# A change to a kernel

A Trainium2 kernel in Tile. Each change is traced through the code before it is run; then its result is given, and at the end why.

## The inputs

From the reference program:

~~~python
D_MODEL = 2048
BATCH = 1
SEQ = 512
DEPTH = 1
A_HEADS = 16
A_KV_HEADS = 4
A_HEAD_DIM = 64
A_GROUP = A_HEADS // A_KV_HEADS
WINDOW = 128
A_BLOCK = 128
A_Q_WIDTH = A_HEADS * A_HEAD_DIM
A_KV_WIDTH = A_KV_HEADS * A_HEAD_DIM
N_BUCKETS = 32
MAX_DISTANCE = 128
B_HEADS = 4
B_KEY_DIM = 128
B_VAL_DIM = 256
B_QK_WIDTH = B_HEADS * B_KEY_DIM
B_V_WIDTH = B_HEADS * B_VAL_DIM
B_GATE_RANK = 16
B_GATE_TAU = 16.0
B_CHUNK = 64
D_FF = -(-(8 * D_MODEL) // (3 * 256)) * 256
EPS = 1e-6
NEG_INF = -1e30
IN_SPLITS = (A_Q_WIDTH, A_KV_WIDTH, A_KV_WIDTH,
             B_QK_WIDTH, B_QK_WIDTH, B_V_WIDTH, B_GATE_RANK, B_V_WIDTH,
             D_MODEL, D_MODEL)
IN_WIDTH = sum(IN_SPLITS)
kernel_name = "hybrid_swa_sink_gla_gated_merge"
_drawn_inputs = setup_inputs
def setup_inputs(seed: int = 0) -> dict:
    key = jax.random.key(seed)
    ks = jax.random.split(key, 20)
    L = DEPTH
    def w(k, shape, fan_in):
        return jax.random.normal(k, shape, jnp.float32) * (fan_in ** -0.5)
    def gain(k, shape):
        return 1.0 + 0.02 * jax.random.normal(k, shape, jnp.float32)
    return {
        "x": jax.random.normal(ks[0], (BATCH, SEQ, D_MODEL), jnp.float32),
        "norm_mix_g": gain(ks[1], (L, D_MODEL)),
        "w_in": w(ks[2], (L, D_MODEL, IN_WIDTH), D_MODEL),
        "sinks": 0.5 * jax.random.normal(ks[3], (L, A_HEADS), jnp.float32),
        "rel_bias": 0.5 * jax.random.normal(ks[4], (N_BUCKETS, A_HEADS), jnp.float32),
        "w_gate_up": w(ks[5], (L, B_GATE_RANK, B_QK_WIDTH), B_GATE_RANK),
        "b_gate": 0.1 * jax.random.normal(ks[6], (L, B_QK_WIDTH), jnp.float32),
        "gla_norm_g": gain(ks[7], (L, B_VAL_DIM)),
        "w_proj_a": w(ks[8], (L, A_Q_WIDTH, D_MODEL), A_Q_WIDTH),
        "w_proj_b": w(ks[9], (L, B_V_WIDTH, D_MODEL), B_V_WIDTH),
        "w_out": w(ks[10], (L, D_MODEL, D_MODEL), D_MODEL),
        "norm_ffn_g": gain(ks[11], (L, D_MODEL)),
        "w_ffn_gate": w(ks[12], (L, D_MODEL, D_FF), D_MODEL),
        "w_ffn_up": w(ks[13], (L, D_MODEL, D_FF), D_MODEL),
        "w_ffn_down": w(ks[14], (L, D_FF, D_MODEL), D_FF),
        "norm_final_g": gain(ks[15], (D_MODEL,)),
    }
def setup_inputs(seed=0):
    import zlib
    import numpy as np
    out = dict(_drawn_inputs(seed))
    spreads = {}
    factors = {'norm_mix_g': 3.677,
     'sinks': 64.0,
     'b_gate': 3.666,
     'gla_norm_g': 8.0,
     'norm_ffn_g': 12.559,
     'norm_final_g': 7.537}
    for name, (base, spread) in spreads.items():
        noise = np.random.default_rng([zlib.crc32(name.encode()), seed]).standard_normal(out[name].shape)
        drawn = base * np.exp(spread * noise) if base else spread * noise
        out[name] = __import__('jax').numpy.asarray(drawn.astype(out[name].dtype))
    for name, factor in factors.items():
        out[name] = (out[name] * factor).astype(out[name].dtype)
    return out
~~~

## The kernel

This version passes the check below. Parts that the changes do not touch are left out, as marked.

~~~python
# ... lines 1 to 5 stand in the diff
from concourse import mybir
from concourse.masks import make_identity
from concourse._compat import with_exitstack
F32 = mybir.dt.float32
F32R = mybir.dt.float32r
U8 = mybir.dt.uint8
AF = mybir.ActivationFunctionType
ALU = mybir.AluOpType
AX = mybir.AxisListType
P = 128
D = 2048
T = 512
KD = D // P
NT = T // P
A_HEADS, A_KV, HD = 16, 4, 64
WINDOW = 128
N_BUCKETS, MAX_DISTANCE = 32, 128
B_HEADS, DK, DV, CHUNK = 4, 128, 256, 64
NCH = T // CHUNK
RANK = 16
TAU = 16.0
FF = 5632
NB = FF // T
EPS = 1e-6
NEG_INF = -1e30
QA0 = 0
KA0 = QA0 + A_HEADS * HD
VA0 = KA0 + A_KV * HD
QB0 = VA0 + A_KV * HD
KB0 = QB0 + B_HEADS * DK
VB0 = KB0 + B_HEADS * DK
GL0 = VB0 + B_HEADS * DV
OG0 = GL0 + RANK
# ... lines 39 to 45 stand in the diff
    outside = np.full((A_HEADS, TLEN), NEG_INF, np.float32)
    for t in range(TLEN):
        dist = 255 - t
        if 0 <= dist < WINDOW:
            if dist < max_exact:
                bucket = dist
            else:
                bucket = max_exact + int(
                    math.log(dist / max_exact)
                    / math.log(MAX_DISTANCE / max_exact)
                    * (N_BUCKETS - max_exact)
                )
                bucket = min(bucket, N_BUCKETS - 1)
            onehot[bucket, t] = 1.0
# ... lines 60 to 94 stand in the diff
    DRAM = bass.MemoryType.DRAM
    const = ctx.enter_context(tc.tile_pool(name="const", bufs=1))
    wpool = ctx.enter_context(tc.tile_pool(name="wpool", bufs=2))
    tpool = ctx.enter_context(tc.tile_pool(name="tpool", bufs=N_SLOTS))
    small = ctx.enter_context(tc.tile_pool(name="small", bufs=4))
    psm = ctx.enter_context(tc.tile_pool(name="psm", bufs=4, space=PSUM))
    psa = ctx.enter_context(tc.tile_pool(name="psa", bufs=4, space=PSUM))
    dram = ctx.enter_context(tc.tile_pool(name="dram", bufs=1, space=DRAM))
    def slot(name, dtype=F32):
        return tpool.tile([P, T], dtype, tag="t", name=name)
    def mm_bank(name):
# ... lines 106 to 154 stand in the diff
        nc.vector.tensor_scalar(
            out=ms, in0=ssq, scalar1=1.0 / n, scalar2=EPS, op0=ALU.mult, op1=ALU.add
        )
# ... lines 158 to 175 stand in the diff
                rhs=ones[:, 0:1],
# ... lines 177 to 244 stand in the diff
    nc.sync.dma_start(rbt, rel_bias)
    outm = slot("outm")
    nc.sync.dma_start(outm[0:A_HEADS, 0:TLEN], outside)
    ps_rb = aux_bank("ps_rb")
    nc.tensor.matmul(
        ps_rb[0:A_HEADS, 0:TLEN], lhsT=rbt, rhs=oh[0:N_BUCKETS, 0:TLEN], start=True, stop=True
# ... lines 251 to 263 left out
    for m in range(2):
        kf = slot(f"kf_{m}")
        nc.vector.tensor_tensor(out=kf, in0=kv_banks[m], in1=rb1, op=ALU.mult)
        for half in range(2):
            g = 2 * m + half
            rows = slice(half * HD, (half + 1) * HD)
# ... lines 270 to 278 left out
    for m in range(2):
        vf = slot(f"vf_{m}")
        nc.vector.tensor_tensor(out=vf, in0=kv_banks[2 + m], in1=rb1, op=ALU.mult)
        bank = aux_bank(f"ps_v_{m}")
# ... lines 283 to 286 left out
        for n in range(NT):
            src = bank[:, n * P : (n + 1) * P].rearrange("p (g d) -> p g d", g=2)
            hi = vst[n][:, 2 * m : 2 * m + 2, 0, :]
            nc.scalar.copy(hi, src)
            nc.vector.tensor_tensor(
                out=vst[n][:, 2 * m : 2 * m + 2, 1, :],
                in0=src,
                in1=hi.bitcast(F32),
# ... lines 295 to 301 stand in the diff
        mx = small.tile([P, 4], F32, tag="mx", name=f"mx_{g}_{n}")
        den = small.tile([P, 4], F32, tag="den", name=f"den_{g}_{n}")
        ss = []
        for hp in range(2):
            ps = aux_bank(f"ps_s_{g}_{n}_{hp}").rearrange("p (h k) -> p h k", h=2)
            for hh in range(2):
                q = qs[2 * hp + hh][:, n * P : (n + 1) * P]
                nc.tensor.matmul(ps[:, hh, 0:nk], lhsT=q, rhs=kh[g][:, keys], start=True, stop=False)
                nc.tensor.matmul(ps[:, hh, 0:nk], lhsT=q, rhs=kl[g][:, keys], start=False, stop=True)
# ... lines 311 to 325 left out
        for h in range(4):
            s = ss[h // 2][:, h % 2, 0:nk]
            nc.scalar.activation(
                s, s, AF.Exp, bias=nmx[:, h : h + 1], accum_out=den[:, h : h + 1]
            )
        rden = small.tile([P, 4], F32, tag="rden", name=f"rden_{g}_{n}")
        nc.vector.tensor_tensor(out=den, in0=den, in1=es, op=ALU.add)
        nc.vector.reciprocal(rden, den)
# ... lines 334 to 339 stand in the diff
            for h in range(4):
                nc.tensor.transpose(
                    out=bank[:, h * P : (h + 1) * P],
                    in_=ss[h // 2][:, h % 2, kb * P : (kb + 1) * P],
                    identity=ident,
                )
            ph = slot(f"ph_{g}_{n}_{kb}", F32R)
            pl = slot(f"pl_{g}_{n}_{kb}", F32R)
            split(ph, pl, bank)
            pTs.append((ph, pl))
        po = aux_bank(f"ps_o_{g}_{n}")
        for i, (ph, pl) in enumerate(pTs):
            v = vst[n - len(pTs) + 1 + i][:, g, :, :].rearrange("p s d -> p (s d)")
            nc.tensor.matmul(po, lhsT=v, rhs=ph, start=(i == 0), stop=False)
            nc.tensor.matmul(po, lhsT=v, rhs=pl, start=False, stop=(i == len(pTs) - 1))
        part = slot(f"part_{g}_{n}")
        nc.scalar.copy(part[0:HD], po[HD:P])
        for h in range(4):
            nc.vector.tensor_tensor(
                out=oA[2 * g + h // 2][(h % 2) * HD : (h % 2 + 1) * HD, n * P : (n + 1) * P],
                in0=po[0:HD, h * P : (h + 1) * P],
# ... lines 361 to 366 stand in the diff
            b = slot(f"bias_{g}_{hp}").rearrange("p (h k) -> p h k", h=2)
            h0 = 4 * g + 2 * hp
            src = bass.AP(
                bias_d.tensor,
                bias_d.offset + h0 * P * TLEN + (P - 1),
                [[TLEN - 1, P], [P * TLEN, 2], [1, 2 * P]],
# ... lines 373 to 379 stand in the diff
            nc.vector.tensor_tensor(out=qf, in0=banks[m], in1=rb1, op=ALU.mult)
            for half in range(2):
                rows = slice(half * HD, (half + 1) * HD)
                other = slice((1 - half) * HD, (2 - half) * HD)
                q = slot(f"q_{g}_{m}_{half}", F32R)
                nc.scalar.activation(q[rows], qf[rows], AF.Copy, scale=HD**-0.5)
                nc.vector.scalar_tensor_tensor(
                    out=q[other],
                    in0=qf[rows],
                    scalar=HD**-0.5,
                    in1=q[rows].bitcast(F32),
                    op0=ALU.mult,
                    op1=ALU.subtract,
# ... lines 393 to 469 stand in the diff
        az = slot(f"az_{h}")
        nc.scalar.activation(az, ps_z, AF.Abs, bias=bcol)
        nc.scalar.activation(az, az, AF.Exp, scale=-1.0)
        nc.scalar.activation(az, az, AF.Ln, bias=1.0)
        lg = slot(f"lg_{h}")
        nc.vector.tensor_scalar(
            out=lg, in0=ps_z, scalar1=bcol, scalar2=0.0, op0=ALU.add, op1=ALU.min
        )
        nc.vector.tensor_tensor(out=lg, in0=lg, in1=az, op=ALU.subtract)
        b = slot(f"b_{h}")
# ... lines 480 to 564 stand in the diff
            s2 = slot(f"obsq_{h}_{m}")
            nc.scalar.activation(s2, o, AF.Square)
            if sq is None:
# ... lines 568 to 594 stand in the diff
            hs.append(slot(f"{name}h_{i}", F32R))
# ... lines 596 to 639 stand in the diff
                in0=hT,
                scalar=gcol,
                in1=zh[m].bitcast(F32),
                op0=ALU.mult,
                op1=ALU.subtract,
            )
            if m == 0:
                nc.scalar.activation(hsq, hT, AF.Square)
            else:
# ... lines 649 to 681 stand in the diff
                fh.append(slot(f"fh_{blk}_{pair}_{m}", F32R))
# ... lines 683 to 761 stand in the diff
~~~

## The check

Each version is built for the chip and then run in the instruction-level simulator with its race detector on. The run must end, and the outputs must be finite and agree with the reference within bounds. A version can fail by a data race, a semaphore race, a deadlock, NaN or inf, wrong values, a read of memory that it has not written, or a refusal by the build. The simulator fills memory that was never written with NaN and refuses most reads of bytes that still belong to an earlier tile. Tile gives a tile its slot at its first write; tiles of one tag take their slots in the order in which the code first writes them, while other ready work may be reordered; a deadlock over slots is found when the kernel is built.

## Change 1, to the kernel above

~~~diff
--- before.py
+++ after.py
@@ -1,5 +1,6 @@
 import math
 from contextlib import ExitStack
+from functools import partial
 import numpy as np
 import concourse.bass as bass
 import concourse.tile as tile
@@ -39,7 +40,8 @@
 GA0 = OG0 + B_HEADS * DV
 GB0 = GA0 + D
 TLEN = 383
-N_SLOTS = 70
+N_SLOTS = 73
+CW = 2048
 def shape_constants():
     max_exact = N_BUCKETS // 2
     onehot = np.zeros((N_BUCKETS, TLEN), np.float32)
@@ -60,35 +62,68 @@
             outside[:, t] = 0.0
     s = np.arange(P)[:, None]
     c = np.arange(T)[None, :] % P
-    causal = ((s // CHUNK == c // CHUNK) & (s <= c)).astype(np.float32)
+    seen = ((s // CHUNK == c // CHUNK) & (s <= c)) | (s // CHUNK < c // CHUNK)
     carry = np.ones((P, T), np.float32)
     carry[:, ::CHUNK] = 0.0
-    return {"onehot": onehot, "outside": outside, "causal": causal, "carry": carry}
+    return {"onehot": onehot, "outside": outside, "seen": seen.astype(np.float32), "carry": carry}
+def weight_pieces(w_in, w_proj_a, w_proj_b, w_out, w_ffn_gate, w_ffn_up, w_ffn_down):
+    pieces = []
+    def cut(w, r0, c0, nk, cols):
+        block = w[r0 : r0 + nk * P, c0 : c0 + cols].reshape(nk, P, cols)
+        pieces.append(block.transpose(1, 0, 2).reshape(P, CW))
+    def pair(w, c0):
+        for r0 in range(0, w.shape[0], 8 * P):
+            cut(w, r0, c0, 8, 2 * P)
+    def wide(w, c0):
+        for r0 in range(0, w.shape[0], T):
+            cut(w, r0, c0, 4, T)
+    wide(w_in, KA0)
+    for g in range(A_KV):
+        pair(w_in, QA0 + g * 2 * P)
+    for c in range(2):
+        wide(w_in, VB0 + c * T)
+        pair(w_in, QB0 + c * 2 * P)
+        pair(w_in, KB0 + c * 2 * P)
+        for h in (2 * c, 2 * c + 1):
+            pair(w_in, OG0 + h * DV)
+    for gate, w in ((GA0, w_proj_a), (GB0, w_proj_b)):
+        for m0 in range(0, KD, 2):
+            pair(w_in, gate + m0 * P)
+            pair(w, m0 * P)
+    for m0 in range(0, KD, 2):
+        pair(w_out, m0 * P)
+    def up(blk):
+        for c0 in (blk * T, blk * T + 2 * P):
+            pair(w_ffn_gate, c0)
+            pair(w_ffn_up, c0)
+    up(0)
+    for blk in range(NB):
+        if blk + 1 < NB:
+            up(blk + 1)
+        for _ in range(2 if blk == NB - 1 else 1):
+            for dq in range(4):
+                cut(w_ffn_down, blk * T, dq * T, 4, T)
+    return np.stack(pieces)
 @with_exitstack
 def hybrid_layer(
     ctx: ExitStack,
     tc: tile.TileContext,
-    x: bass.AP,
-    norm_mix_g: bass.AP,
-    w_in: bass.AP,
+    xT: bass.AP,
+    g_mix: bass.AP,
+    pieces: bass.AP,
+    w_low: bass.AP,
     sinks: bass.AP,
     rel_bias: bass.AP,
     w_gate_up: bass.AP,
     b_gate: bass.AP,
     gla_norm_g: bass.AP,
-    w_proj_a: bass.AP,
-    w_proj_b: bass.AP,
-    w_out: bass.AP,
-    norm_ffn_g: bass.AP,
-    w_ffn_gate: bass.AP,
-    w_ffn_up: bass.AP,
-    w_ffn_down: bass.AP,
-    norm_final_g: bass.AP,
+    g_ffn: bass.AP,
+    g_final: bass.AP,
     onehot: bass.AP,
     outside: bass.AP,
-    causal: bass.AP,
+    seen: bass.AP,
     carry: bass.AP,
-    out: bass.AP,
+    outT: bass.AP,
 ):
     nc = tc.nc
     PSUM = bass.MemoryType.PSUM
@@ -106,49 +141,58 @@
         return psm.tile([P, T], F32, tag="mm", name=name)
     def aux_bank(name):
         return psa.tile([P, T], F32, tag="aux", name=name)
+    def const_from(src, name):
+        t = const.tile(list(src.shape), F32, name=name)
+        nc.sync.dma_start(t, src)
+        return t
+    g_mix_sb = const_from(g_mix, "g_mix_sb")
     ident = const.tile([P, P], F32, name="ident")
     make_identity(nc, ident)
     ones = const.tile([P, P], F32, name="ones")
     nc.vector.memset(ones, 1.0)
     halves = const.tile([P, 4], F32, name="halves")
     nc.vector.memset(halves, -0.5)
-    g_mix = const.tile([P, KD], F32, name="g_mix")
-    with nc.allow_non_contiguous_dma(reason="a gain per partition"):
-        nc.sync.dma_start(g_mix, norm_mix_g[0].rearrange("(k p) -> p k", p=P))
+    mA_d = dram.tile([KD, P, T], F32, name="mA_d")
+    bias_d = dram.tile([A_HEADS, P, TLEN], F32, name="bias_d")
     def split(dst_hi, dst_lo, src):
         nc.scalar.copy(dst_hi, src)
         nc.vector.tensor_tensor(out=dst_lo, in0=src, in1=dst_hi.bitcast(F32), op=ALU.subtract)
-    def load_w(src, ko, cols, name):
-        wf = wpool.tile([P, ko, cols], F32, tag="wf", name=f"wf_{name}")
-        nc.sync.dma_start(wf, src.rearrange("(k p) c -> p k c", p=P))
-        wh = wpool.tile([P, ko, cols], F32R, tag="wh", name=f"wh_{name}")
-        wl = wpool.tile([P, ko, cols], F32R, tag="wl", name=f"wl_{name}")
-        split(wh, wl, wf)
-        return wh, wl
+    n_pieces = pieces.shape[0]
+    ahead = []
+    def load_piece(i):
+        wf = wpool.tile([P, CW], F32, tag="wf", name=f"wf_{i}", bufs=3)
+        wh = wpool.tile([P, CW], F32R, tag="wh", name=f"wh_{i}")
+        wl = wf.bitcast(F32R)
+        if i:
+            nc.sync.dma_start(wf, pieces[i])
+            split(wh, wl, wf)
+        ahead.append((wf, wh, wl))
+    taken = [0]
+    side = []
+    def next_piece(cols, steps=1):
+        i = taken[0]
+        taken[0] += 1
+        if i + 1 < n_pieces:
+            load_piece(i + 1)
+        _, wh, wl = ahead[i]
+        for _ in range(steps):
+            if side:
+                side.pop(0)()
+        return (t.rearrange("p (k c) -> p k c", c=cols) for t in (wh, wl))
     def mm3(ps, ah, al, bh, bl, first, last):
         nc.tensor.matmul(ps, lhsT=ah, rhs=bh, start=first, stop=False)
         nc.tensor.matmul(ps, lhsT=ah, rhs=bl, start=False, stop=False)
         nc.tensor.matmul(ps, lhsT=al, rhs=bh, start=False, stop=last)
-    def project(w, col, rows, rh, rl, name, width=2):
-        nk = rows // P
-        per = 2048 // (P * width)
-        banks = [mm_bank(f"ps_{name}_{m}") for m in range(width)]
-        for k0 in range(0, nk, per):
-            wh, wl = load_w(
-                w[k0 * P : (k0 + per) * P, col : col + P * width], per, P * width, f"{name}_{k0}"
-            )
-            for m in range(width):
-                for j in range(per):
+    def project(rh, rl, name):
+        nk = len(rh)
+        banks = [mm_bank(f"ps_{name}_{m}") for m in range(2)]
+        for k0 in range(0, nk, 8):
+            wh, wl = next_piece(2 * P)
+            for m in range(2):
+                cols = slice(m * P, (m + 1) * P)
+                for j in range(8):
                     k = k0 + j
-                    mm3(
-                        banks[m],
-                        wh[:, j, m * P : (m + 1) * P],
-                        wl[:, j, m * P : (m + 1) * P],
-                        rh[k],
-                        rl[k],
-                        k == 0,
-                        k == nk - 1,
-                    )
+                    mm3(banks[m], wh[:, j, cols], wl[:, j, cols], rh[k], rl[k], k == 0, k == nk - 1)
         return banks
     def inv_rms(ssq, n, name, cols=4):
         ms = small.tile([P, cols], F32, tag="ms", name=f"ms_{name}")
@@ -158,18 +202,18 @@
         r = small.tile([P, cols], F32, tag="rstd", name=f"rstd_{name}")
         nc.gpsimd.tensor_tensor(out=r, in0=ms, in1=halves[:, :cols], op=ALU.pow)
         return r
-    def across(r, name):
+    def across(r, name, cols=4):
         bank = aux_bank(f"ps_b_{name}")
-        for tt in range(NT):
+        for tt in range(cols):
             diag = small.tile([P, P], F32, tag="diag", name=f"diag_{name}_{tt}")
             nc.vector.tensor_scalar_mul(diag, ident, r[:, tt : tt + 1])
             nc.tensor.matmul(
                 bank[:, tt * P : (tt + 1) * P], lhsT=ones, rhs=diag, start=True, stop=True
             )
         return bank
-    def token_sums(sq, name):
+    def token_sums(sq, name, cols=4):
         bank = aux_bank(f"ps_s_{name}")
-        for tt in range(NT):
+        for tt in range(cols):
             nc.tensor.matmul(
                 bank[:, tt : tt + 1],
                 lhsT=sq[:, tt * P : (tt + 1) * P],
@@ -177,68 +221,54 @@
                 start=True,
                 stop=True,
             )
-        return bank[:, 0:NT]
-    xT_d = dram.tile([KD, P, T], F32, name="xT_d")
-    mA_d = dram.tile([KD, P, T], F32, name="mA_d")
-    h_d = dram.tile([T, D], F32, name="h_d")
-    bias_d = dram.tile([A_HEADS, P, TLEN], F32, name="bias_d")
-    uh = [None] * KD
-    ul = [None] * KD
-    ssq = const.tile([P, NT, NT], F32, name="ssq")
+        return bank[:, 0:cols]
+    uh, ul = [], []
+    ssq = const.tile([P, T], F32, name="ssq")
     kv_banks = [mm_bank(f"ps_kv_{m}") for m in range(4)]
+    load_piece(0)
     for c in range(4):
-        xa = []
-        for tt in range(NT):
-            xt = slot(f"x_{c}_{tt}")
-            nc.sync.dma_start(xt, x[0, tt * P : (tt + 1) * P, c * T : (c + 1) * T])
-            xa.append(xt)
-        wh, wl = load_w(w_in[0, c * T : (c + 1) * T, KA0 : KA0 + T], 4, T, f"kv_{c}")
+        if c:
+            wh, wl = next_piece(T)
         for j in range(4):
             k = 4 * c + j
-            bank = aux_bank(f"ps_x_{k}")
-            for tt in range(NT):
-                nc.tensor.transpose(
-                    out=bank[:, tt * P : (tt + 1) * P],
-                    in_=xa[tt][:, j * P : (j + 1) * P],
-                    identity=ident,
-                )
-            uh[k] = slot(f"uh_{k}", F32R)
-            ul[k] = slot(f"ul_{k}", F32R)
-            nc.scalar.activation(uh[k], bank, AF.Copy, scale=g_mix[:, k : k + 1])
+            xt = slot(f"x_{k}")
+            nc.sync.dma_start(xt, xT[k])
+            if c == 0:
+                piece = slice(j * T, (j + 1) * T)
+                wf0, wh0, wl0 = (t[:, piece] for t in ahead[0])
+                nc.sync.dma_start(wf0, pieces[0][:, piece])
+                split(wh0, wl0, wf0)
+            uh.append(slot(f"uh_{k}", F32R))
+            ul.append(slot(f"ul_{k}", F32R))
+            gcol = g_mix_sb[:, k : k + 1]
+            nc.scalar.activation(uh[k], xt, AF.Copy, scale=gcol)
             nc.vector.scalar_tensor_tensor(
                 out=ul[k],
-                in0=bank,
-                scalar=g_mix[:, k : k + 1],
+                in0=xt,
+                scalar=gcol,
                 in1=uh[k].bitcast(F32),
                 op0=ALU.mult,
                 op1=ALU.subtract,
             )
-            xT = slot(f"xT_{k}")
-            nc.scalar.copy(xT, bank)
-            nc.sync.dma_start(xT_d[k], xT)
-        for tt in range(NT):
-            sq = slot(f"xsq_{c}_{tt}")
-            nc.scalar.activation(sq, xa[tt], AF.Square, accum_out=ssq[:, tt, c : c + 1])
+            if k == 0:
+                nc.scalar.activation(ssq, xt, AF.Square)
+            else:
+                sq = slot(f"xsq_{k}")
+                nc.scalar.activation(sq, xt, AF.Square)
+                nc.vector.tensor_tensor(out=ssq, in0=ssq, in1=sq, op=ALU.add)
+        if c == 0:
+            wh, wl = next_piece(T)
         for j in range(4):
             k = 4 * c + j
             for m in range(4):
-                mm3(
-                    kv_banks[m],
-                    wh[:, j, m * P : (m + 1) * P],
-                    wl[:, j, m * P : (m + 1) * P],
-                    uh[k],
-                    ul[k],
-                    k == 0,
-                    k == KD - 1,
-                )
-    ssum = small.tile([P, NT], F32, tag="ssum", name="ssum")
-    nc.vector.tensor_reduce(out=ssum, in_=ssq, axis=AX.X, op=ALU.add)
+                cols = slice(m * P, (m + 1) * P)
+                mm3(kv_banks[m], wh[:, j, cols], wl[:, j, cols], uh[k], ul[k], k == 0, k == KD - 1)
     rstd1 = const.tile([P, NT], F32, name="rstd1")
-    nc.vector.tensor_copy(rstd1, inv_rms(ssum, D, "mix"))
+    nc.vector.tensor_copy(rstd1, inv_rms(token_sums(ssq, "mix"), D, "mix"))
     rb1 = const.tile([P, T], F32, name="rb1")
     nc.vector.tensor_copy(rb1, across(rstd1, "mix"))
     sink_b = const.tile([P, A_HEADS], F32, name="sink_b")
-    nc.sync.dma_start(sink_b, sinks[0:1, :].to_broadcast([P, A_HEADS]))
+    nc.sync.dma_start(sink_b, sinks.to_broadcast([P, A_HEADS]))
     oh = slot("oh")
     nc.sync.dma_start(oh[0:N_BUCKETS, 0:TLEN], onehot)
     rbt = small.tile([N_BUCKETS, A_HEADS], F32, tag="rbt", name="rbt", bufs=1)
@@ -295,7 +325,7 @@
                 op=ALU.subtract,
             )
     oA = [slot(f"oA_{j}") for j in range(A_HEADS // 2)]
-    def attention_block(g, n, qs, bias):
+    def attention_weights(g, n, qs, bias, held):
         lo = 0 if n else P
         keys = slice((n - 1) * P if n else 0, (n + 1) * P)
         nk = 2 * P - lo
@@ -334,6 +364,10 @@
         for h in range(4):
             s = ss[h // 2][:, h % 2, 0:nk]
             nc.vector.tensor_scalar_mul(s, s, rden[:, h : h + 1])
+        held[g, n] = ss
+    def attention_values(g, n, held):
+        ss = held.pop((g, n))
+        nk = 2 * P if n else P
         pTs = []
         for kb in range(nk // P):
             bank = aux_bank(f"ps_pT_{g}_{n}_{kb}")
@@ -361,6 +395,7 @@
                 in1=part[0:HD, h * P : (h + 1) * P],
                 op=ALU.add,
             )
+    held = {}
     for g in range(A_KV):
         bias = []
         for hp in range(2):
@@ -373,7 +408,7 @@
             )
             nc.sync.dma_start(b, src)
             bias.append(b)
-        banks = project(w_in[0], QA0 + g * 4 * HD, D, uh, ul, f"qa{g}")
+        banks = project(uh, ul, f"qa{g}")
         qs = []
         for m in range(2):
             qf = slot(f"qf_{g}_{m}")
@@ -393,77 +428,67 @@
                 )
                 qs.append(q)
         for n in range(NT):
-            attention_block(g, n, qs, bias)
-    carry_sb = const.tile([P, T], F32, name="carry_sb")
-    nc.sync.dma_start(carry_sb, carry)
-    causal_sb = const.tile([P, T], U8, name="causal_sb")
-    causal_f = slot("causal_f")
-    nc.sync.dma_start(causal_f, causal)
-    nc.vector.tensor_copy(causal_sb, causal_f)
-    bg = const.tile([P, B_HEADS], F32, name="bg")
-    gla_g = const.tile([P, 2], F32, name="gla_g")
-    with nc.allow_non_contiguous_dma(reason="a value per partition"):
-        nc.sync.dma_start(bg, b_gate[0].rearrange("(h p) -> p h", p=P))
-        nc.sync.dma_start(gla_g, gla_norm_g[0].rearrange("(v p) -> p v", p=P))
+            side.append(partial(attention_weights, g, n, qs, bias, held))
+            if n:
+                side.append(partial(attention_values, g, n - 1, held))
+        side.append(partial(attention_values, g, NT - 1, held))
+    carry_sb = const_from(carry, "carry_sb")
+    seen_sb = const.tile([P, T], U8, name="seen_sb")
+    seen_f = slot("seen_f")
+    nc.sync.dma_start(seen_f, seen)
+    nc.vector.tensor_copy(seen_sb, seen_f)
+    bg = const_from(b_gate, "bg")
+    gla_g = const_from(gla_norm_g, "gla_g")
     wgu = const.tile([2 * RANK, B_HEADS * DK], F32, name="wgu")
-    nc.sync.dma_start(wgu[0:RANK], w_gate_up[0])
-    nc.sync.dma_start(wgu[RANK : 2 * RANK], w_gate_up[0])
+    nc.sync.dma_start(wgu[0:RANK], w_gate_up)
+    nc.sync.dma_start(wgu[RANK : 2 * RANK], w_gate_up)
     wg = small.tile([P, KD, RANK], F32, tag="wg", name="wg", bufs=1)
-    nc.sync.dma_start(wg, w_in[0, :, GL0 : GL0 + RANK].rearrange("(k p) c -> p k c", p=P))
-    wgs = wpool.tile([P, KD, P], F32R, tag="wh", name="wgs")
-    nc.gpsimd.memset(wgs.bitcast(F32), 0.0)
-    nc.scalar.copy(wgs[:, :, 0:RANK], wg)
-    nc.vector.tensor_tensor(
-        out=wgs[:, :, RANK : 2 * RANK],
-        in0=wg,
-        in1=wgs[:, :, 0:RANK].bitcast(F32),
-        op=ALU.subtract,
-    )
-    ps_gl = mm_bank("ps_gl")
-    for k in range(KD):
-        nc.tensor.matmul(ps_gl, lhsT=wgs[:, k, :], rhs=uh[k], start=(k == 0), stop=False)
-        nc.tensor.matmul(ps_gl, lhsT=wgs[:, k, :], rhs=ul[k], start=False, stop=(k == KD - 1))
+    nc.sync.dma_start(wg, w_low)
     glow = const.tile([2 * RANK, T], F32, name="glow")
-    nc.vector.tensor_tensor(out=glow, in0=ps_gl[0 : 2 * RANK], in1=rb1[0 : 2 * RANK], op=ALU.mult)
+    def low_rank():
+        wgs = wpool.tile([P, KD, P], F32R, tag="wh", name="wgs")
+        nc.gpsimd.memset(wgs.bitcast(F32), 0.0)
+        nc.scalar.copy(wgs[:, :, 0:RANK], wg)
+        nc.vector.tensor_tensor(
+            out=wgs[:, :, RANK : 2 * RANK],
+            in0=wg,
+            in1=wgs[:, :, 0:RANK].bitcast(F32),
+            op=ALU.subtract,
+        )
+        ps_gl = mm_bank("ps_gl")
+        for k in range(KD):
+            nc.tensor.matmul(ps_gl, lhsT=wgs[:, k, :], rhs=uh[k], start=(k == 0), stop=False)
+            nc.tensor.matmul(ps_gl, lhsT=wgs[:, k, :], rhs=ul[k], start=False, stop=(k == KD - 1))
+        nc.vector.tensor_tensor(
+            out=glow, in0=ps_gl[0 : 2 * RANK], in1=rb1[0 : 2 * RANK], op=ALU.mult
+        )
     def gla_values(c):
         banks = [mm_bank(f"ps_vb_{c}_{tt}") for tt in range(NT)]
-        for q in range(4):
-            col = VB0 + c * T
-            wh, wl = load_w(w_in[0, q * T : (q + 1) * T, col : col + T], 4, T, f"vb{c}_{q}")
+        for k0 in range(0, KD, 4):
+            wh, wl = next_piece(T)
             for j in range(4):
-                k = 4 * q + j
+                k = k0 + j
                 for tt in range(NT):
-                    mm3(
-                        banks[tt],
-                        uh[k][:, tt * P : (tt + 1) * P],
-                        ul[k][:, tt * P : (tt + 1) * P],
-                        wh[:, j, :],
-                        wl[:, j, :],
-                        k == 0,
-                        k == KD - 1,
-                    )
+                    cols = slice(tt * P, (tt + 1) * P)
+                    mm3(banks[tt], uh[k][:, cols], ul[k][:, cols], wh[:, j, :], wl[:, j, :], k == 0, k == KD - 1)
         vs = []
         for tt in range(NT):
             v = slot(f"vb_{c}_{tt}")
             nc.scalar.activation(v, banks[tt], AF.Copy, scale=rstd1[:, tt : tt + 1])
             vs.append(v)
         return vs
-    oB = []
-    def gla_head(h, qbank, kbank, obanks, vs):
-        q = slot(f"qb_{h}")
-        nc.vector.tensor_tensor(out=q, in0=qbank, in1=rb1, op=ALU.mult)
-        k = slot(f"kb_{h}")
-        nc.vector.tensor_tensor(out=k, in0=kbank, in1=rb1, op=ALU.mult)
-        og = []
-        for m in range(2):
-            o = slot(f"og_{h}_{m}")
-            nc.vector.tensor_tensor(out=o, in0=obanks[m], in1=rb1, op=ALU.mult)
-            e = slot(f"oge_{h}_{m}")
-            nc.scalar.activation(e, o, AF.Exp, scale=-1.0)
-            nc.vector.tensor_scalar_add(e, e, 1.0)
-            nc.vector.reciprocal(e, e)
-            nc.vector.tensor_tensor(out=o, in0=o, in1=e, op=ALU.mult)
-            og.append(o)
+    def scaled(banks, name):
+        got = []
+        for m, bank in enumerate(banks):
+            t = slot(f"{name}_{m}")
+            nc.vector.tensor_tensor(out=t, in0=bank, in1=rb1, op=ALU.mult)
+            got.append(t)
+        return got
+    oB = [None] * (2 * B_HEADS)
+    pairs = [slice(p * P, (p + 1) * P) for p in range(NT)]
+    def chunked(t):
+        return t.rearrange("p (n c) -> p n c", c=CHUNK)
+    def gla_gate(h, q, k, st):
         ps_z = aux_bank(f"ps_z_{h}")
         nc.tensor.matmul(ps_z, lhsT=wgu[:, h * DK : (h + 1) * DK], rhs=glow, start=True, stop=True)
         bcol = bg[:, h : h + 1]
@@ -480,85 +505,112 @@
         nc.vector.tensor_tensor_scan(
             out=b, data0=carry_sb, data1=lg, initial=0.0, op0=ALU.mult, op1=ALU.add
         )
-        bv = b.rearrange("p (n c) -> p n c", c=CHUNK)
-        rest = slot(f"rest_{h}")
+        bv = chunked(b)
+        ks = slot(f"ks_{h}")
         nc.vector.tensor_tensor(
-            out=rest.rearrange("p (n c) -> p n c", c=CHUNK),
+            out=chunked(ks),
             in0=bv[:, :, CHUNK - 1 : CHUNK].to_broadcast([P, NCH, CHUNK]),
             in1=bv,
             op=ALU.subtract,
         )
         decay = small.tile([P, NCH], F32, tag="decay", name=f"decay_{h}")
         nc.scalar.activation(decay, bv[:, :, CHUNK - 1], AF.Exp, scale=1.0 / TAU)
+        dv = decay.rearrange("p (n c) -> p n c", c=2)
+        into = small.tile([P, NT, 2], F32, tag="into", name=f"into_{h}")
+        outof = small.tile([P, NT, 2], F32, tag="outof", name=f"outof_{h}")
+        whole = small.tile([P, NT], F32, tag="whole", name=f"whole_{h}")
+        nc.gpsimd.memset(into, 1.0)
+        nc.gpsimd.memset(outof, 1.0)
+        nc.vector.tensor_copy(into[:, :, 1], dv[:, :, 0])
+        nc.vector.tensor_copy(outof[:, :, 0], dv[:, :, 1])
+        nc.vector.tensor_tensor(out=whole, in0=dv[:, :, 0], in1=dv[:, :, 1], op=ALU.mult)
         eb = slot(f"eb_{h}")
         nc.scalar.activation(eb, b, AF.Exp, scale=1.0 / TAU)
         nc.scalar.activation(b, b, AF.Exp, scale=-1.0 / TAU)
-        nc.scalar.activation(rest, rest, AF.Exp, scale=1.0 / TAU)
+        nc.scalar.activation(ks, ks, AF.Exp, scale=1.0 / TAU)
         nc.vector.scalar_tensor_tensor(
             out=q, in0=q, scalar=DK**-0.5, in1=eb, op0=ALU.mult, op1=ALU.mult
         )
         nc.vector.tensor_tensor(out=b, in0=b, in1=k, op=ALU.mult)
-        nc.vector.tensor_tensor(out=rest, in0=rest, in1=k, op=ALU.mult)
-        ps_k = aux_bank(f"ps_ks_{h}")
-        for tt in range(NT):
-            cols = slice(tt * P, (tt + 1) * P)
-            nc.tensor.transpose(out=ps_k[:, cols], in_=rest[:, cols], identity=ident)
-        ks = slot(f"ks_{h}")
-        nc.scalar.copy(ks, ps_k)
+        nc.vector.tensor_tensor(out=ks, in0=ks, in1=k, op=ALU.mult)
+        q2, ks2 = eb, lg
+        for to, of, by in ((q2, q, into), (ks2, ks, outof)):
+            nc.vector.tensor_tensor(
+                out=chunked(to),
+                in0=chunked(of),
+                in1=by.rearrange("p a (b o) -> p (a b) o", o=1).to_broadcast([P, NCH, CHUNK]),
+                op=ALU.mult,
+            )
+        st.update(q=q, kd=b, ks=ks, q2=q2, ks2=ks2, whole=whole)
+    def gla_scores(h, st):
         ps_t = aux_bank(f"ps_att_{h}")
-        for tt in range(NT):
-            cols = slice(tt * P, (tt + 1) * P)
-            nc.tensor.matmul(ps_t[:, cols], lhsT=b[:, cols], rhs=q[:, cols], start=True, stop=True)
+        for cols in pairs:
+            nc.tensor.matmul(
+                ps_t[:, cols], lhsT=st["kd"][:, cols], rhs=st["q"][:, cols], start=True, stop=True
+            )
+        for p in range(NT):
+            first = slice(p * P, p * P + CHUNK)
+            second = slice(p * P + CHUNK, (p + 1) * P)
+            nc.tensor.matmul(
+                ps_t[0:CHUNK, second],
+                lhsT=st["ks"][:, first],
+                rhs=st["q"][:, second],
+                start=True,
+                stop=True,
+            )
         att = slot(f"att_{h}")
         nc.gpsimd.memset(att, 0.0)
-        nc.vector.copy_predicated(att, causal_sb, ps_t)
-        vcol = (h % 2) * DV
+        nc.vector.copy_predicated(att, seen_sb, ps_t)
+        ps_k = aux_bank(f"ps_ks_{h}")
+        for cols in pairs:
+            nc.tensor.transpose(out=ps_k[:, cols], in_=st["ks2"][:, cols], identity=ident)
+        ksT = slot(f"ksT_{h}")
+        nc.scalar.copy(ksT, ps_k)
+        st.update(att=att, ksT=ksT)
+    def gla_states(h, vs, st):
+        vcol = slice((h % 2) * DV, (h % 2 + 1) * DV)
         states = [None]
-        for n in range(NCH - 1):
-            rows = slice((n % 2) * CHUNK, (n % 2 + 1) * CHUNK)
-            cols = slice((n // 2) * P, (n // 2 + 1) * P)
-            if n % 2 == 0:
-                ps_d = aux_bank(f"ps_d_{h}_{n}")
-                st = slot(f"st_{h}_{n}")
-            half = slice((n % 2) * DV, (n % 2 + 1) * DV)
+        two = [slot(f"st_{h}_{i}") for i in range(2)]
+        for p in range(NT - 1):
+            ps_d = aux_bank(f"ps_d_{h}_{p}")
             nc.tensor.matmul(
-                ps_d[:, half],
-                lhsT=ks[rows, cols],
-                rhs=vs[n // 2][rows, vcol : vcol + DV],
-                start=True,
-                stop=True,
-            )
-            if n == 0:
-                nc.vector.tensor_copy(st[:, half], ps_d[:, half])
+                ps_d[:, 0:DV], lhsT=st["ksT"][:, pairs[p]], rhs=vs[p][:, vcol], start=True, stop=True
+            )
+            s = two[p // 2][:, (p % 2) * DV : (p % 2 + 1) * DV]
+            if p == 0:
+                nc.scalar.copy(s, ps_d[:, 0:DV])
             else:
                 nc.vector.scalar_tensor_tensor(
-                    out=st[:, half],
-                    in0=states[n],
-                    scalar=decay[:, n : n + 1],
-                    in1=ps_d[:, half],
+                    out=s,
+                    in0=states[p],
+                    scalar=st["whole"][:, p : p + 1],
+                    in1=ps_d[:, 0:DV],
                     op0=ALU.mult,
                     op1=ALU.add,
                 )
-            states.append(st[:, half])
-        os_, sq = [], None
+            states.append(s)
+        st["states"] = states
+    def gla_outputs(h, vs, st):
+        sq = None
+        st["o"] = []
         for m in range(2):
             po = aux_bank(f"ps_ob_{h}_{m}")
-            vm = slice(vcol + m * P, vcol + (m + 1) * P)
-            for tt in range(NT):
-                cols = slice(tt * P, (tt + 1) * P)
+            vm = slice((h % 2) * DV + m * P, (h % 2) * DV + (m + 1) * P)
+            for p, cols in enumerate(pairs):
                 nc.tensor.matmul(
-                    po[:, cols], lhsT=vs[tt][:, vm], rhs=att[:, cols], start=True, stop=False
+                    po[:, cols],
+                    lhsT=vs[p][:, vm],
+                    rhs=st["att"][:, cols],
+                    start=True,
+                    stop=(p == 0),
                 )
-                for n in (2 * tt, 2 * tt + 1):
-                    if n == 0:
-                        continue
-                    cc = slice(n * CHUNK, (n + 1) * CHUNK)
+                if p:
                     nc.tensor.matmul(
-                        po[:, cc],
-                        lhsT=states[n][:, m * P : (m + 1) * P],
-                        rhs=q[:, cc],
+                        po[:, cols],
+                        lhsT=st["states"][p][:, m * P : (m + 1) * P],
+                        rhs=st["q2"][:, cols],
                         start=False,
-                        stop=(n % 2 == 1),
+                        stop=True,
                     )
             o = slot(f"ob_{h}_{m}")
             nc.scalar.copy(o, po)
@@ -568,27 +620,39 @@
                 sq = s2
             else:
                 nc.vector.tensor_tensor(out=sq, in0=sq, in1=s2, op=ALU.add)
-            os_.append(o)
-        r = inv_rms(token_sums(sq, f"ob{h}"), DV, f"ob{h}")
-        rb = across(r, f"ob{h}")
+            st["o"].append(o)
+        st["r"] = inv_rms(token_sums(sq, f"ob{h}"), DV, f"ob{h}")
+    def gla_normed(h, st, og):
+        rb = across(st["r"], f"ob{h}")
         for m in range(2):
+            o = st["o"][m]
             nc.vector.scalar_tensor_tensor(
-                out=os_[m],
-                in0=os_[m],
-                scalar=gla_g[:, m : m + 1],
-                in1=rb,
-                op0=ALU.mult,
-                op1=ALU.mult,
-            )
-            nc.vector.tensor_tensor(out=os_[m], in0=os_[m], in1=og[m], op=ALU.mult)
-            oB.append(os_[m])
+                out=o, in0=o, scalar=gla_g[:, m : m + 1], in1=rb, op0=ALU.mult, op1=ALU.mult
+            )
+            nc.vector.tensor_tensor(out=o, in0=o, in1=og[m], op=ALU.mult)
+            oB[2 * h + m] = o
+    def swish(o, name):
+        e = slot(f"e_{name}")
+        nc.scalar.activation(e, o, AF.Exp, scale=-1.0)
+        nc.vector.tensor_scalar_add(e, e, 1.0)
+        nc.vector.reciprocal(e, e)
+        nc.vector.tensor_tensor(out=o, in0=o, in1=e, op=ALU.mult)
+    side.append(low_rank)
     for c in range(2):
         vs = gla_values(c)
-        for h in (2 * c, 2 * c + 1):
-            (qbank,) = project(w_in[0], QB0 + h * DK, D, uh, ul, f"qb{h}", width=1)
-            (kbank,) = project(w_in[0], KB0 + h * DK, D, uh, ul, f"kb{h}", width=1)
-            obanks = project(w_in[0], OG0 + h * DV, D, uh, ul, f"og{h}")
-            gla_head(h, qbank, kbank, obanks, vs)
+        qb = scaled(project(uh, ul, f"qb{c}"), f"qb{c}")
+        kb = scaled(project(uh, ul, f"kb{c}"), f"kb{c}")
+        for i in range(2):
+            h = 2 * c + i
+            st = {}
+            side.append(partial(gla_gate, h, qb[i], kb[i], st))
+            side.append(partial(gla_scores, h, st))
+            side.append(partial(gla_states, h, vs, st))
+            side.append(partial(gla_outputs, h, vs, st))
+            og = scaled(project(uh, ul, f"og{h}"), f"og{h}")
+            for m in range(2):
+                side.append(partial(swish, og[m], f"og{h}_{m}"))
+            side.append(partial(gla_normed, h, st, og))
     def halves_of(tiles, name):
         hs, ls = [], []
         for i, t in enumerate(tiles):
@@ -596,44 +660,45 @@
             ls.append(slot(f"{name}l_{i}", F32R))
             split(hs[i], ls[i], t)
         return hs, ls
-    def gated(col, wp, yh, yl, m0, name):
-        gates = []
-        for m, bank in enumerate(project(w_in[0], col + m0 * P, D, uh, ul, f"g{name}{m0}")):
-            s = slot(f"sg{name}_{m0 + m}")
-            nc.vector.tensor_tensor(out=s, in0=bank, in1=rb1, op=ALU.mult)
+    def gated(yh, yl, m0, name):
+        gates = scaled(project(uh, ul, f"g{name}{m0}"), f"sg{name}{m0}")
+        for s in gates:
             nc.scalar.activation(s, s, AF.Sigmoid)
-            gates.append(s)
-        banks = project(wp, m0 * P, len(yh) * P, yh, yl, f"p{name}{m0}")
+        banks = project(yh, yl, f"p{name}{m0}")
         for s, bank in zip(gates, banks):
             nc.vector.tensor_tensor(out=s, in0=bank, in1=s, op=ALU.mult)
         return gates
+    while any(getattr(f, "func", None) in (attention_weights, attention_values) for f in side):
+        side.pop(0)()
     oAh, oAl = halves_of(oA, "oA")
     for m0 in range(0, KD, 2):
-        for m, y in enumerate(gated(GA0, w_proj_a[0], oAh, oAl, m0, "a")):
+        for m, y in enumerate(gated(oAh, oAl, m0, "a")):
             nc.sync.dma_start(mA_d[m0 + m], y)
+    while side:
+        side.pop(0)()
     oBh, oBl = halves_of(oB, "oB")
     merged = []
     for m0 in range(0, KD, 2):
-        for m, y in enumerate(gated(GB0, w_proj_b[0], oBh, oBl, m0, "b")):
+        for m, y in enumerate(gated(oBh, oBl, m0, "b")):
             ya = slot(f"ya_{m0 + m}")
             nc.sync.dma_start(ya, mA_d[m0 + m])
             nc.vector.tensor_tensor(out=y, in0=y, in1=ya, op=ALU.add)
             merged.append(y)
     mh, ml = halves_of(merged, "mg")
-    g_ffn = const.tile([P, KD], F32, name="g_ffn")
-    with nc.allow_non_contiguous_dma(reason="a gain per partition"):
-        nc.sync.dma_start(g_ffn, norm_ffn_g[0].rearrange("(k p) -> p k", p=P))
+    g_ffn_sb = const_from(g_ffn, "g_ffn_sb")
+    h_d = dram.tile([KD, P, T], F32, name="h_d")
     zh, zl = [], []
     hsq = const.tile([P, T], F32, name="hsq")
     for m0 in range(0, KD, 2):
-        for i, bank in enumerate(project(w_out[0], m0 * P, D, mh, ml, f"wo{m0}")):
+        for i, bank in enumerate(project(mh, ml, f"wo{m0}")):
             m = m0 + i
             hT = slot(f"hT_{m}")
-            nc.sync.dma_start(hT, xT_d[m])
+            nc.sync.dma_start(hT, xT[m])
             nc.vector.tensor_tensor(out=hT, in0=bank, in1=hT, op=ALU.add)
+            nc.sync.dma_start(h_d[m], hT)
             zh.append(slot(f"zh_{m}", F32R))
             zl.append(slot(f"zl_{m}", F32R))
-            gcol = g_ffn[:, m : m + 1]
+            gcol = g_ffn_sb[:, m : m + 1]
             nc.scalar.activation(zh[m], hT, AF.Copy, scale=gcol)
             nc.vector.scalar_tensor_tensor(
                 out=zl[m],
@@ -649,33 +714,25 @@
                 s2 = slot(f"hsq_{m}")
                 nc.scalar.activation(s2, hT, AF.Square)
                 nc.vector.tensor_tensor(out=hsq, in0=hsq, in1=s2, op=ALU.add)
-            bank2 = aux_bank(f"ps_h_{m}")
-            for tt in range(NT):
-                cols = slice(tt * P, (tt + 1) * P)
-                nc.tensor.transpose(out=bank2[:, cols], in_=hT[:, cols], identity=ident)
-            ht = slot(f"ht_{m}")
-            nc.scalar.copy(ht, bank2)
-            nc.sync.dma_start(
-                h_d[:, m * P : (m + 1) * P].rearrange("(t p) d -> p t d", p=P),
-                ht.rearrange("p (t d) -> p t d", t=NT),
-            )
     rb2 = const.tile([P, T], F32, name="rb2")
-    nc.vector.tensor_copy(rb2, across(inv_rms(token_sums(hsq, "ffn"), D, "ffn"), "ffn"))
-    acc = [[None] * 4 for _ in range(NT)]
-    ssq3 = const.tile([P, NT, 4], F32, name="ssq3")
+    def second_norm():
+        nc.vector.tensor_copy(rb2, across(inv_rms(token_sums(hsq, "ffn"), D, "ffn"), "ffn"))
+    acc = [None] * KD
     def ffn_up(blk):
         fh, fl = [], []
         for pair in range(2):
-            col = blk * T + pair * 2 * P
             gs = []
-            for m, bank in enumerate(project(w_ffn_gate[0], col, D, zh, zl, f"fg{blk}_{pair}")):
+            banks = project(zh, zl, f"fg{blk}_{pair}")
+            if blk == 0 and pair == 0:
+                second_norm()
+            for m, bank in enumerate(banks):
                 g = slot(f"g_{blk}_{pair}_{m}")
                 nc.vector.tensor_tensor(out=g, in0=bank, in1=rb2, op=ALU.mult)
                 s = slot(f"gs_{blk}_{pair}_{m}")
                 nc.scalar.activation(s, g, AF.Sigmoid)
                 nc.vector.tensor_tensor(out=g, in0=g, in1=s, op=ALU.mult)
                 gs.append(g)
-            for m, bank in enumerate(project(w_ffn_up[0], col, D, zh, zl, f"fu{blk}_{pair}")):
+            for m, bank in enumerate(project(zh, zl, f"fu{blk}_{pair}")):
                 u = slot(f"u_{blk}_{pair}_{m}")
                 nc.vector.tensor_tensor(out=u, in0=bank, in1=rb2, op=ALU.mult)
                 nc.vector.tensor_tensor(out=u, in0=u, in1=gs[m], op=ALU.mult)
@@ -683,79 +740,93 @@
                 fl.append(slot(f"fl_{blk}_{pair}_{m}", F32R))
                 split(fh[-1], fl[-1], u)
         return fh, fl
-    def ffn_down(blk, fh, fl):
+    def ffn_down(blk, fh, fl, cols, done=None):
         for dq in range(4):
-            wh, wl = load_w(
-                w_ffn_down[0, blk * T : (blk + 1) * T, dq * T : (dq + 1) * T], 4, T, f"fd{blk}_{dq}"
-            )
-            for tt in range(NT):
-                cols = slice(tt * P, (tt + 1) * P)
-                bank = mm_bank(f"ps_fd_{blk}_{dq}_{tt}")
+            wh, wl = next_piece(T)
+            for i in range(4):
+                m = 4 * dq + i
+                bank = mm_bank(f"ps_fd_{blk}_{m}_{cols.start}")
+                ws = slice(i * P, (i + 1) * P)
                 for j in range(4):
-                    mm3(bank, fh[j][:, cols], fl[j][:, cols], wh[:, j, :], wl[:, j, :], j == 0, j == 3)
+                    mm3(bank[:, cols], wh[:, j, ws], wl[:, j, ws], fh[j][:, cols], fl[j][:, cols], j == 0, j == 3)
                 if blk == 0:
-                    a = slot(f"acc_{tt}_{dq}")
-                    nc.sync.dma_start(a, h_d[tt * P : (tt + 1) * P, dq * T : (dq + 1) * T])
-                    acc[tt][dq] = a
-                a = acc[tt][dq]
-                nc.vector.tensor_tensor(out=a, in0=bank, in1=a, op=ALU.add)
-                if blk == NB - 1:
-                    sq = slot(f"osq_{tt}_{dq}")
-                    nc.scalar.activation(sq, a, AF.Square, accum_out=ssq3[:, tt, dq : dq + 1])
+                    acc[m] = slot(f"acc_{m}")
+                    nc.sync.dma_start(acc[m], h_d[m])
+                a = acc[m][:, cols]
+                nc.vector.tensor_tensor(out=a, in0=bank[:, cols], in1=a, op=ALU.add)
+                if done is not None:
+                    done(m, a)
     ff = ffn_up(0)
-    for blk in range(NB):
-        nxt = ffn_up(blk + 1) if blk + 1 < NB else None
-        ffn_down(blk, *ff)
+    for blk in range(NB - 1):
+        nxt = ffn_up(blk + 1)
+        ffn_down(blk, *ff, slice(0, T))
         ff = nxt
-    g_fin = []
-    for dq in range(4):
-        g = slot(f"g_fin_{dq}")
-        nc.sync.dma_start(
-            g, norm_final_g.rearrange("(o d) -> o d", o=1)[:, dq * T : (dq + 1) * T].to_broadcast([P, T])
-        )
-        g_fin.append(g)
-    for tt in range(NT):
-        s3 = small.tile([P, 1], F32, tag="s3", name=f"s3_{tt}")
-        nc.vector.tensor_reduce(out=s3, in_=ssq3[:, tt, :], axis=AX.X, op=ALU.add)
-        r = inv_rms(s3, D, f"fin{tt}", cols=1)
-        for dq in range(4):
-            a = acc[tt][dq]
+    g_final_sb = const_from(g_final, "g_final_sb")
+    HT = T // 2
+    for half in range(2):
+        cols = slice(half * HT, (half + 1) * HT)
+        sums = slot(f"osum_{half}")[:, 0:HT]
+        def squared(m, a):
+            if m == 0:
+                nc.scalar.activation(sums, a, AF.Square)
+            else:
+                s2 = slot(f"osq_{half}_{m}")[:, 0:HT]
+                nc.scalar.activation(s2, a, AF.Square)
+                nc.vector.tensor_tensor(out=sums, in0=sums, in1=s2, op=ALU.add)
+        ffn_down(NB - 1, *ff, cols, done=squared)
+        r = inv_rms(token_sums(sums, f"fin{half}", 2), D, f"fin{half}", 2)
+        rb3 = across(r, f"fin{half}", 2)
+        for m in range(KD):
+            a = acc[m][:, cols]
             nc.vector.scalar_tensor_tensor(
-                out=a, in0=a, scalar=r, in1=g_fin[dq], op0=ALU.mult, op1=ALU.mult
-            )
-            nc.sync.dma_start(out[0, tt * P : (tt + 1) * P, dq * T : (dq + 1) * T], a)
-_INS = [
-    "x",
-    "norm_mix_g",
-    "w_in",
-    "sinks",
-    "rel_bias",
-    "w_gate_up",
-    "b_gate",
-    "gla_norm_g",
-    "w_proj_a",
-    "w_proj_b",
-    "w_out",
-    "norm_ffn_g",
-    "w_ffn_gate",
-    "w_ffn_up",
-    "w_ffn_down",
-    "norm_final_g",
-]
+                out=a,
+                in0=a,
+                scalar=g_final_sb[:, m : m + 1],
+                in1=rb3[:, 0:HT],
+                op0=ALU.mult,
+                op1=ALU.mult,
+            )
+            nc.sync.dma_start(outT[m][:, cols], a)
 def kernel(**inputs):
     import concourse.bacc as bacc
     from concourse.bass_utils import run_bass_kernel_spmd
+    a = {n: np.asarray(v) for n, v in inputs.items()}
+    def by_partition(v):
+        return np.ascontiguousarray(v.reshape(-1, P).T)
     nc = bacc.Bacc("TRN2", target_bir_lowering=False, num_devices=1)
-    given = {n: np.ascontiguousarray(inputs[n]) for n in _INS}
+    w_in = a["w_in"][0]
+    given = {
+        "xT": np.ascontiguousarray(a["x"][0].T).reshape(KD, P, T),
+        "g_mix": by_partition(a["norm_mix_g"][0]),
+        "pieces": weight_pieces(
+            w_in,
+            a["w_proj_a"][0],
+            a["w_proj_b"][0],
+            a["w_out"][0],
+            a["w_ffn_gate"][0],
+            a["w_ffn_up"][0],
+            a["w_ffn_down"][0],
+        ),
+        "w_low": np.ascontiguousarray(
+            w_in[:, GL0 : GL0 + RANK].reshape(KD, P, RANK).transpose(1, 0, 2)
+        ),
+        "sinks": np.ascontiguousarray(a["sinks"][0:1]),
+        "rel_bias": np.ascontiguousarray(a["rel_bias"]),
+        "w_gate_up": np.ascontiguousarray(a["w_gate_up"][0]),
+        "b_gate": by_partition(a["b_gate"][0]),
+        "gla_norm_g": by_partition(a["gla_norm_g"][0]),
+        "g_ffn": by_partition(a["norm_ffn_g"][0]),
+        "g_final": by_partition(a["norm_final_g"]),
+    }
     given.update(shape_constants())
     arrays, args = {}, []
-    for n, a in given.items():
-        arrays[f"in_{n}_dram"] = a
+    for n, v in given.items():
+        arrays[f"in_{n}_dram"] = v
         args.append(
-            nc.dram_tensor(f"in_{n}_dram", a.shape, mybir.dt.from_np(a.dtype), kind="ExternalInput").ap()
+            nc.dram_tensor(f"in_{n}_dram", v.shape, mybir.dt.from_np(v.dtype), kind="ExternalInput").ap()
         )
-    args.append(nc.dram_tensor("out_0_dram", (1, T, D), F32, kind="ExternalOutput").ap())
+    args.append(nc.dram_tensor("out_0_dram", (KD, P, T), F32, kind="ExternalOutput").ap())
     with tile.TileContext(nc) as tc:
         hybrid_layer(tc, *args)
     r = run_bass_kernel_spmd(nc, [arrays], core_ids=[0])
-    return r.results[0]["out_0_dram"]
+    return np.ascontiguousarray(r.results[0]["out_0_dram"].reshape(D, T).T).reshape(1, T, D)
~~~

### Trace

**1. The diff in order.**
- Slots go from 70 to 73. `CW = 2048` and `weight_pieces` are new. The mask becomes `seen`.
- The weight loader becomes `load_piece` (tag `wf` with 3 buffers, tag `wh` with 2, `wl` a view of `wf`). `next_piece` also pops one function off `side`.
- The input loop reads `xT`, and `ssq` becomes [P, 512].
- Attention is cut into `attention_weights` and `attention_values`, queued on `side`.
- `low_rank` (tag `wh`, one mm bank) and the GLA stages are queued as well.
- GLA states go by pairs of chunks.
- The FFN output is transposed, and its last block runs in halves.

**2. Does the order of `pieces` match the order of use?**
- The k/v projection takes 4 pieces, then q takes 2 per group.
- For each `c`: 4 for v, 2 for q, 2 for k, 2 for each of two og heads.
- The gate and projection pairs follow: 16 rows of tiles give 2 pieces, and `w_proj_a` with 1024 rows gives 1.
- The last FFN block lists its down pieces twice, and `ffn_down` runs twice.

The orders agree.

**3. Is the in-place split sound?** `wl = wf.bitcast(F32R)`, and `split` first copies `wf` to `wh`, then writes `wf - wh` over `wf` at equal addresses. Both engines read the piece before it is overwritten. For piece 0 each 512-column part is loaded and split before `next_piece`. As to the order of reads and writes, this closes.

**4. Is the paired GLA algebra right?** `ks` carries the decay to its chunk's end and `q` the decay from its chunk's start, so `ks[first]` against `q[second]` is the cross-chunk score written to `ps_t[0:CHUNK, second]`. `into` multiplies the second chunk of q by the first chunk's decay, `outof` the first chunk of k by the second's, and `whole` is their product. `q2, ks2 = eb, lg` reuse tiles whose last earlier readers stand above. The restarted matmul covers exactly the columns and partitions it replaces. The values are right.

**5. How fast is `side` drained?** `next_piece(cols, steps=1)` pops one item, and no caller passes `steps`. A group queues W0, W1, V0, W2, V1, W3, V2, V3, which is 8 items, for 32 in all. Group 0's project finds the list empty. Groups 1, 2 and 3 pop 2 each, which makes 6. Each `c` of the GLA loop pops 4+2+2+2+2 = 12, so the loop pops 24 and the sum is 30. Two attention items remain, V2 and V3 of group 3. `while any(...)` runs those two. `low_rank`, queued after all the attention items, is then at the head of `side`.

**6. When does `low_rank` run, and what does it need?** The next call of `next_piece` is in `gated(oAh, oAl, 0, "a")`, in its `project(uh, ul, ...)` at `k0 = 0`. Call that piece i.
- `load_piece(i + 1)` first writes `wh_{i+1}`. Tag `wh` has 2 buffers, so they now hold `wh_i` and `wh_{i+1}`.
- `side.pop(0)()` runs `low_rank`, whose `wgs = wpool.tile([P, KD, P], F32R, tag="wh", ...)` is first written by the memset. It needs a third `wh` buffer, and so the release of `wh_i`.
- `wh_i` is released by the `mm3` matmuls of this project, which come after the pop in the code.

Could those matmuls be reordered ahead of `wgs`? Their inputs are ready, but they make the first writes of the banks `ps_ga0_0` and `ps_ga0_1`, tag `mm`. In the code the first write of `ps_gl`, same tag, comes before: `low_rank` writes it inside `next_piece`, and the project's banks are written only after it returns. The `mm_bank` calls come earlier, but a tile takes its slot at its first write. So the project's banks wait behind `ps_gl`, `ps_gl` waits for `wgs`, `wgs` waits for `wh_i`, and `wh_i` waits for the project's matmuls. Nothing outside this circle can free a `wh` buffer. Four mm banks do not help, because the order holds whatever the number of free banks. The cycle is closed.

**7. Do the 73 slots hold the backlog before that?** The allocations of `kh`, `kl`, `vst` and `ss` are in left-out lines; the uses show [P, 512] tiles. If all are slots, the live tiles after V0 and W2 of group 1 (in the first q project of GLA) are:
- `uh`/`ul` 32, `vst` 4, `kh`/`kl` of groups 1 to 3: 6;
- `oA` 4, since these are taken at first write;
- bias and q of groups 1 to 3: 18;
- `ss` of two blocks: 4, and `vs` 4.

That is 72, and the two `qb` tiles make 74. Early transposes of V1 can free two `ss` slots, but then `ph` and `pl` of V1 ask for 74 again.

At the third og project, after W2 of group 3, the list is 32, `vst` 4, `kh`/`kl` 2, `oA` 8, bias and q 6, `ss` 4, `vs` 8, q/k 8 and og 4, which is 76, and two more og tiles make 78. The slots are thus overrun too, and this point is met earlier than step 6. It rests on unseen allocations, while step 6 does not.

**8. Remaining places.**
- Space: slots and weights go from 188 to 186 KiB, `ssq` adds about 2 KiB, and the small tiles add a few hundred bytes. The full total cannot be formed because some small allocations are left out.
- GPSIMD touches no PSUM: the memsets go to `att`, `into`, `outof` and `wgs`, all SBUF.
- `copy_predicated` and `scalar_tensor_tensor` each take one PSUM tensor input, within the limit that the Trainium skill's page "PSUM — Partial Sum Buffer" gives.
- `glow` is written by `low_rank` before any `gla_gate`, by `side` order.
- `token_sums` with 2 columns reads `sums[:, 0:256]`, which is fully written.

**9. Weighing.** The arithmetic and piece order come out right. The circle of `wgs`, `wh_i` and `ps_gl` follows from printed lines on every schedule, and the overrun of slots points the same way. The forecast is that the build finds a deadlock over slots.

Verdict before the run: it deadlocks (chance of passing: 8 in 100).

### Result

The version deadlocked.

~~~text
DeadlockException: Deadlock detected!
Tile pl_3_0_0_3036 (needed by I-3038, InstTensorTensor from kernel.py::159) is waiting for a slot of tag 't' of pool 'tpool' (bufs=73); all of that tag's slots are held by bias_3_0_1077, bias_3_1_1079, kb0_0_1974, kb0_1_1976, kb1_0_3019, kb1_1_3021, kh_3_522, kl_3_523, oA_0_562, oA_1_563, oA_2_564, oA_3_565, oA_4_566, oA_5_567, og0_0_2144, og0_1_2146, og1_0_2326, og1_1_2328, ph_3_0_0_3035, q_3_0_0_1255, q_3_0_1_1258, q_3_1_0_1263, q_3_1_1_1266, qb0_0_1798, qb0_1_1800, qb1_0_2837, qb1_1_2839, s_3_1_0_2943, s_3_1_1_2951, uh_0_100, uh_10_308, uh_11_317, uh_12_379, uh_13_388, uh_14_397, uh_15_406, [cut]
Tile ps_pT_3_1_0_3195 (needed by I-3196, InstMatmult from kernel.py::375) is waiting for a slot of tag 'aux' of pool 'psa' (bufs=4); all of that tag's slots are held by ps_o_3_0_3039, ps_pT_3_0_0_3030, ps_s_3_2_0_3103, ps_s_3_2_1_3111.
Tile wgs_3461 (needed by I-3462, InstMemset from kernel.py::450) is waiting for a slot of tag 'wh' of pool 'wpool' (bufs=2); all of that tag's slots are held by wh_36_3273, wh_37_3457.
Tile wf_39_3640 (needed by I-3642, InstDMACopy from kernel.py::167) is waiting for a slot of tag 'wf' of pool 'wpool' (bufs=3); all of that tag's slots are held by wf_36_3272, wf_37_3456, wf_38_3547.
If the tiles on a line above must be live at the same time, raise bufs= for their tag or give some of them another tag.
  line 829, in kernel: with tile.TileContext(nc) as tc:
~~~

## Why change 1 failed

Another version passed the same check. Against the failing version:

~~~diff
--- before.py
+++ after.py
@@ -40,7 +40,7 @@
 GA0 = OG0 + B_HEADS * DV
 GB0 = GA0 + D
 TLEN = 383
-N_SLOTS = 73
+N_SLOTS = 69
 CW = 2048
 def shape_constants():
     max_exact = N_BUCKETS // 2
@@ -160,22 +160,23 @@
     n_pieces = pieces.shape[0]
     ahead = []
     def load_piece(i):
-        wf = wpool.tile([P, CW], F32, tag="wf", name=f"wf_{i}", bufs=3)
+        wf = wpool.tile([P, CW], F32, tag="wf", name=f"wf_{i}")
         wh = wpool.tile([P, CW], F32R, tag="wh", name=f"wh_{i}")
-        wl = wf.bitcast(F32R)
+        wl = wpool.tile([P, CW], F32R, tag="wl", name=f"wl_{i}")
         if i:
             nc.sync.dma_start(wf, pieces[i])
             split(wh, wl, wf)
         ahead.append((wf, wh, wl))
     taken = [0]
     side = []
-    def next_piece(cols, steps=1):
+    pace = [4]
+    def next_piece(cols):
         i = taken[0]
         taken[0] += 1
         if i + 1 < n_pieces:
             load_piece(i + 1)
         _, wh, wl = ahead[i]
-        for _ in range(steps):
+        for _ in range(pace[0]):
             if side:
                 side.pop(0)()
         return (t.rearrange("p (k c) -> p k c", c=cols) for t in (wh, wl))
~~~

The message shows tag `t` exhausted at `pl_3_0_0`. With `steps=1`, each `next_piece` pops one of the 32 queued attention items. Groups 1 to 3 pop 6 and the GLA loop up to the third og project pops 20, so `attention_values(3, 0)` runs beside nearly all GLA inputs.

Held, with the cut names inferred:
- `uh`/`ul` 32, `vst` 4, `vb` 8
- `qb`/`kb` 8, `og` 4, `oA` 6
- bias and q 6, `kh_3`/`kl_3` 2
- `s_3_1` 2, `ph_3_0_0` 1

The sum is 73, and `pl` is the 74th. `ps_pT_3_0_0` and `ps_o_3_0` wait for `pl`. The `ps_s_3_2` banks likely wait for their slots behind it in first-write order. With those four `aux` banks held, `ps_pT_3_1_0` cannot start and free `s_3_1`.

`wgs` waits as well, for `wh_36` and `wh_37`. The cause is likely either the starved `mm` banks or the order of `ps_gl` before the gate banks. The message lists no `mm` tile.

`pace = [4]` cures both. Eight pops per project empty each group's eight items, and group 3's go in the first two value pieces, before any `vb` or `qb` slot. `low_rank` then runs at the third, when the `ps_vb` banks are already written and their matmuls can free a `wh` buffer. It passes with 69 slots; the separate `wl` is not what cures the deadlock.

On a chip. The build stops while the instructions are being ordered, so no program exists and nothing reaches a chip.

The trace in hindsight. The forecast was right. Step 6 decided it: `wgs` waiting on the first gate piece and the next, printed as `wh_36` and `wh_37`. Its `ps_gl` link is not shown by the message.

Step 7 found the slot overrun but placed it too early: "ask for 74 again" in group 1. The run passed that point, since `kb1` and `ph_3_0_0` hold slots. Likely the score matmuls of block 3, the last readers of group 1's q tiles, freed slots.

Its later place is right, but "which is 76" counts tiles not yet written. At the stop `oA` holds 6, s 2 and `ph` 1, which makes 73. Step 7 leaned on left-out allocations; the message confirms `kh`, `kl` and s, and the count of 73 supports `vst`. The passing version has neither fault.

To carry over. When work is deferred to a queue drained by a loop, count pops against pushes. At each pop, add up the slots the backlog still holds, and check whether a popped tile shares a tag with one whose readers come later.
